# A change to a kernel

A Trainium2 kernel in Tile for eight cores. Each change is traced through the code before it is run; then its result is given, and at the end why.

## The inputs

From the reference program:

~~~python
D_MODEL = 1024
BATCH = 1
SEQ = 512
DEPTH = 2
N_MIXERS = 2
N_Q_HEADS = 8
N_KV_HEADS = 2
HEAD_DIM = D_MODEL // N_Q_HEADS
Q_PER_KV = N_Q_HEADS // N_KV_HEADS
ROT_DIM = HEAD_DIM // 4
ROPE_THETA = 500000.0
WINDOW = 128
BLOCK = 128
D_RNN = 3 * D_MODEL // 2
N_RNN_BLOCKS = 16
RNN_BLOCK_W = D_RNN // N_RNN_BLOCKS
CONV_W = 4
CONV_LEFT = 2
LRU_C = 8.0
D_FF = 4 * D_MODEL
DN_ALPHA = (2.0 * DEPTH) ** 0.25
DN_BETA = (8.0 * DEPTH) ** -0.25
LN_EPS = 1e-5
ADA_INIT = 0.5
N_ATTN_LAYERS = (DEPTH + N_MIXERS - 1) // N_MIXERS
N_RNN_LAYERS = DEPTH // N_MIXERS
kernel_name = "hybrid_swa_rglru_adaln_deepnorm_encoder"
_drawn_inputs = setup_float32
def setup_float32(seed: int = 0) -> dict:
    key = jax.random.key(0)
    ks = jax.random.split(key, 24)
    nrm = lambda k, shape, s: jax.random.normal(k, shape, jnp.float32) * s
    u = jax.random.uniform(ks[17], (N_RNN_LAYERS, 2, D_RNN), jnp.float32, 0.9, 0.999)
    s_lam = u ** (1.0 / LRU_C)
    lam = jnp.log(s_lam) - jnp.log1p(-s_lam)
    return {
        "x": nrm(ks[0], (BATCH, SEQ, D_MODEL), 1.0),
        "c": nrm(ks[1], (BATCH, D_MODEL), 1.0),
        "ada_w": nrm(ks[2], (DEPTH, 2, D_MODEL, 3 * D_MODEL), ADA_INIT * D_MODEL ** -0.5),
        "ada_b": nrm(ks[3], (DEPTH, 2, 3 * D_MODEL), 0.01),
        "ln_g": 1.0 + nrm(ks[4], (DEPTH, 2, D_MODEL), 0.02),
        "ln_b": nrm(ks[5], (DEPTH, 2, D_MODEL), 0.02),
        "attn_w_in": nrm(ks[6], (N_ATTN_LAYERS, D_MODEL, (N_Q_HEADS + 2 * N_KV_HEADS) * HEAD_DIM), D_MODEL ** -0.5),
        "attn_w_out": nrm(ks[7], (N_ATTN_LAYERS, N_Q_HEADS * HEAD_DIM, D_MODEL), DN_BETA * (N_Q_HEADS * HEAD_DIM) ** -0.5),
        "attn_sinks": nrm(ks[8], (N_ATTN_LAYERS, N_Q_HEADS), 1.0),
        "rnn_w_in": nrm(ks[9], (N_RNN_LAYERS, D_MODEL, 2 * D_RNN), D_MODEL ** -0.5),
        "rnn_conv_w": nrm(ks[10], (N_RNN_LAYERS, CONV_W, D_RNN), CONV_W ** -0.5),
        "rnn_conv_b": nrm(ks[11], (N_RNN_LAYERS, D_RNN), 0.01),
        "rnn_w_a": nrm(ks[12], (N_RNN_LAYERS, 2, N_RNN_BLOCKS, RNN_BLOCK_W, RNN_BLOCK_W), RNN_BLOCK_W ** -0.5),
        "rnn_b_a": nrm(ks[13], (N_RNN_LAYERS, 2, D_RNN), 0.01),
        "rnn_w_x": nrm(ks[14], (N_RNN_LAYERS, 2, N_RNN_BLOCKS, RNN_BLOCK_W, RNN_BLOCK_W), RNN_BLOCK_W ** -0.5),
        "rnn_b_x": nrm(ks[15], (N_RNN_LAYERS, 2, D_RNN), 0.01),
        "rnn_lam": lam,
        "rnn_w_out": nrm(ks[16], (N_RNN_LAYERS, D_RNN, D_MODEL), DN_BETA * D_RNN ** -0.5),
        "mlp_w1": nrm(ks[18], (DEPTH, D_MODEL, D_FF), D_MODEL ** -0.5),
        "mlp_w2": nrm(ks[19], (DEPTH, D_FF, D_MODEL), DN_BETA * D_FF ** -0.5),
    }
def setup_float32(seed=0):
    import zlib
    import numpy as np
    out = dict(_drawn_inputs(seed))
    spreads = {}
    factors = {'attn_sinks': 8.0, 'rnn_conv_b': 3.113, 'rnn_b_a': 64.0, 'rnn_b_x': 30.086}
    for name, (base, spread) in spreads.items():
        noise = np.random.default_rng([zlib.crc32(name.encode()), seed]).standard_normal(out[name].shape)
        drawn = base * np.exp(spread * noise) if base else spread * noise
        out[name] = __import__('jax').numpy.asarray(drawn.astype(out[name].dtype))
    for name, factor in factors.items():
        out[name] = (out[name] * factor).astype(out[name].dtype)
    return out
def setup_inputs():
    return {k: jnp.asarray(v).astype(jnp.bfloat16) for k, v in setup_float32(0).items()}
~~~

## The kernel

This version passes the check below. Lines that stand in the diff are not repeated here, as marked.

~~~python
import numpy as np
import ml_dtypes
import concourse.bass as bass
from concourse import mybir
BF = mybir.dt.bfloat16
F32 = mybir.dt.float32
AF = mybir.ActivationFunctionType
OP = mybir.AluOpType
AX = ("core_a", "core_b", "hbm")
GROUPS = [list(range(8))]
# ... lines 11 to 16 stand in the diff
        "ada_b": (None, None, AX),
        "rnn_conv_w": (None, None, AX),
        "rnn_conv_b": (None, AX),
        "rnn_w_a": (None, None, AX, None, None),
        "rnn_b_a": (None, None, AX),
        "rnn_w_x": (None, None, AX, None, None),
        "rnn_b_x": (None, None, AX),
        "rnn_lam": (None, None, AX),
        "mlp_w1": (None, None, AX),
        "mlp_w2": (None, AX, None),
    }
def _tables():
    mask = np.full((8, 128, 384), NEG, np.float32)
    cs = np.zeros((8, 32, 896), np.float32)
    inv = 500000.0 ** (-np.arange(0, 32, 2, dtype=np.float64) / 32)
    for r in range(8):
        q = 64 * r + np.arange(64)
        k = 128 * (r // 4) + np.arange(384)
        ok = np.abs(q[:, None] - k[None, :]) <= 128
        m = np.where(ok, 0.0, NEG)
        mask[r, :64] = m
        mask[r, 64:] = m
        for pos, o in ((k, 0), (q, 768)):
            ang = (pos[None, :] * inv[:, None]).astype(np.float32)
            n = len(pos)
            cs[r, 0:16, o:o + n] = np.cos(ang)
            cs[r, 16:32, o:o + n] = np.cos(ang)
            cs[r, 0:16, o + n:o + 2 * n] = np.sin(ang)
            cs[r, 16:32, o + n:o + 2 * n] = np.sin(ang)
    const = np.zeros((128, 160), np.float32)
    const[:, :128] = np.eye(128)
    for i in range(16):
        const[16 + i, 128 + i] = -1.0
        const[i, 128 + 16 + i] = 1.0
    b = ml_dtypes.bfloat16
    return mask.astype(b), cs.astype(b), const.astype(b)
def kernel(tc, ins, outs):
    nc = tc.nc
    mask_np, cs_np, const_np = _tables()
    mask_d = nc.inline_tensor(mask_np, name="mask_tab")
    cs_d = nc.inline_tensor(cs_np, name="cs_tab")
    const_d = nc.inline_tensor(const_np, name="const_tab")
    V, S, P, T = nc.vector, nc.scalar, nc.gpsimd, nc.tensor
    with tc.sbuf_pool(name="w", bufs=1) as wp, tc.sbuf_pool(name="a", bufs=1) as ap, \
# ... lines 61 to 137 stand in the diff
        T.transpose(pv[:, 0:84], vt1[:], const[0:84, 0:84])
        vec = ap.tile([128, 84], F32, name="vec")
        V.tensor_copy(vec[:], pv[:, 0:84])
        th = ap.tile([128, 8], F32, name="th")
        S.activation(th[:], vec[:, 0:8], AF.Tanh, scale=0.5)
        hc = ap.tile([128, 8], F32, name="hc")
        V.tensor_scalar(hc[:], vec[:, 0:8], 0.5, None, op0=OP.mult)
        sc = ap.tile([128, 8], BF, name="sc")
        V.scalar_tensor_tensor(sc[:], th[:], 1.0, hc[:], op0=OP.add, op1=OP.mult)
        def ada_gemv(i, dst):
            pt = ps()
            for j in range(3):
                for k in range(8):
                    T.matmul(pt[:, j:j + 1], aw[:, i, k, j * 128:(j + 1) * 128], sc[:, k:k + 1],
# ... lines 152 to 160 stand in the diff
            for c2 in range(2):
                c = cp * 2 + c2
                for i in range(3):
                    T.transpose(px[:, c2 * 512 + i * 128:c2 * 512 + (i + 1) * 128],
                                xw[:, i, c * 128:(c + 1) * 128], ident)
            pxs.append(px)
        pxo = ps(BF, 1024)
        for c in range(8):
            T.transpose(pxo[:, c * 64:(c + 1) * 64], xo[:, c * 128:(c + 1) * 128], const[0:64, 0:64])
        Ms = [ap.tile([128, 24], F32, name=f"M{s}c") for s in range(4)]
        P1 = [ap.tile([128, 24], F32, name=f"P1{s}") for s in range(4)]
        Av = [ap.tile([128, 8], F32, name=f"A{s}") for s in range(4)]
# ... lines 173 to 179 stand in the diff
            sca, shf = P1[0][:, 8 + c:9 + c], Ms[0][:, c:c + 1]
            if c % 2 == 0:
                S.activation(hT[:, c, :], src, AF.Identity, bias=shf, scale=sca)
            else:
                V.tensor_scalar(hT[:, c, :], src, sca, shf, op0=OP.mult, op1=OP.add)
# ... lines 185 to 192 stand in the diff
            for k in range(8):
                T.matmul(pk[:, 0:384], wkv[:, k, g * 128:(g + 1) * 128], hT[:, k, :], start=(k == 0), stop=(k == 7))
            S.activation(kT[:, g, :], pk[:, 0:384], AF.Copy)
        vv = ap.tile([128, 3, 256], BF, name="vv")
        for i in range(3):
            pk = ps()
            for k in range(8):
                T.matmul(pk[:, 0:256], hT[:, k, i * 128:(i + 1) * 128], wkv[:, k, 256:512], start=(k == 0), stop=(k == 7))
            S.activation(vv[:, i, :], pk[:, 0:256], AF.Copy)
        for g in range(2):
            pr = ps()
            T.matmul(pr[0:32, 0:384], perm, kT[0:32, g, :], start=True, stop=True)
            t1 = ap.tile([32, 384], F32, name="rk1", tag="rt", bufs=2)
            t2 = ap.tile([32, 384], F32, name="rk2", tag="rt", bufs=2)
            V.tensor_tensor(t1[:], pr[0:32, 0:384], cs[:, 384:768], op=OP.mult)
            V.tensor_tensor(t2[:], kT[0:32, g, :], cs[:, 0:384], op=OP.mult)
            V.tensor_tensor(kT[0:32, g, :], t1[:], t2[:], op=OP.add)
        pq = ps()
        for h in range(8):
            for k in range(8):
                T.matmul(pq[:, h * 64:(h + 1) * 64], wq[:, k, h * 128:(h + 1) * 128], ho[:, k, :],
                         start=(k == 0), stop=(k == 7))
        qT = ap.tile([128, 8, 64], BF, name="qT")
        qf = qT[:].rearrange("p h t -> p (h t)")
        S.activation(qf, pq[:], AF.Copy, scale=128.0 ** -0.5)
        pr = ps()
        T.matmul(pr[0:32, :], perm, qf[0:32, :], start=True, stop=True)
        t1 = ap.tile([32, 8, 64], F32, name="rq1", tag="rt", bufs=2)
        t2 = ap.tile([32, 8, 64], F32, name="rq2", tag="rt", bufs=2)
        cq = cs[:, 768:832].unsqueeze(1).to_broadcast([32, 8, 64])
        sq_ = cs[:, 832:896].unsqueeze(1).to_broadcast([32, 8, 64])
# ... lines 224 to 229 stand in the diff
        mx = ap.tile([128, 4], F32, name="mx")
        nm = ap.tile([128, 4], F32, name="nm")
        sm = ap.tile([128, 4], F32, name="sm")
        es = ap.tile([128, 4], F32, name="es")
        rc = ap.tile([128, 4], F32, name="rc")
        Pb = ap.tile([128, 4, 384], BF, name="Pb")
        dg = ap.tile([128, 4, 128], BF, name="dg")
        for j in range(4):
            s_ = ps()
            T.matmul(s_[:, 0:384], ident, mask[:], start=True, stop=False)
            T.matmul(s_[:, 0:384], qf[:, j * 128:(j + 1) * 128], kT[:, j // 2, :], start=False, stop=True)
            V.reduce_max(mx[:, j:j + 1], s_[:, 0:384], axis=mybir.AxisListType.X)
            V.tensor_scalar(nm[:, j:j + 1], mx[:, j:j + 1], sk[:, j:j + 1], -1.0, op0=OP.max, op1=OP.mult)
            S.activation(Pb[:, j, :], s_[:, 0:384], AF.Exp, bias=nm[:, j:j + 1], accum_out=sm[:, j:j + 1])
            S.activation(es[:, j:j + 1], sk[:, j:j + 1], AF.Exp, bias=nm[:, j:j + 1])
            V.tensor_tensor(rc[:, j:j + 1], sm[:, j:j + 1], es[:, j:j + 1], op=OP.add)
            V.reciprocal(rc[:, j:j + 1], rc[:, j:j + 1])
            V.tensor_scalar(dg[:, j, :], ident, rc[:, j:j + 1], None, op0=OP.mult)
        PT = ap.tile([128, 3, 512], BF, name="PT")
        pts = [ps() for _ in range(3)]
        for j in range(4):
            for i in range(3):
                T.matmul(pts[i][:, j * 128:(j + 1) * 128], Pb[:, j, i * 128:(i + 1) * 128], dg[:, j, :], start=True, stop=True)
        for i in range(3):
            if i == 1:
                S.activation(PT[:, i, :], pts[i][:], AF.Copy)
            else:
                V.tensor_copy(PT[:, i, :], pts[i][:])
        po = ps()
        for g in range(2):
            for i in range(3):
                T.matmul(po[:, g * 256:(g + 1) * 256], vv[:, i, g * 128:(g + 1) * 128], PT[:, i, g * 256:(g + 1) * 256],
# ... lines 262 to 404 stand in the diff
            P.tensor_tensor(z2[:], z2[:], z[:], op=OP.mult)
# ... lines 406 to 464 stand in the diff
~~~

## The check

Each version is built for the chip and then run in the instruction-level simulator with its race detector on. The run must end, and the outputs must be finite and agree with the reference within bounds. A version can fail by a data race, a semaphore race, a deadlock, NaN or inf, wrong values, a read of memory that it has not written, or a refusal by the build. The simulator fills memory that was never written with NaN and refuses most reads of bytes that still belong to an earlier tile. Tile gives a tile its slot at its first write; tiles of one tag take their slots in the order in which the code first writes them, while other ready work may be reordered; a deadlock over slots is found when the kernel is built.

## Change 1, to the kernel above

~~~diff
--- before.py
+++ after.py
@@ -11,6 +11,8 @@
 ALPHA = 4.0 ** 0.25
 EPS = 1e-5
 NEG = -1e30
+DEP = mybir.DependencyInfo(mybir.DependencyClass.Sync, mybir.DependencyReason.DATA)
+ET = mybir.EngineType
 def input_shard_spec():
     return {
         "ada_w": (None, None, None, AX),
@@ -61,77 +63,81 @@
             tc.psum_pool(name="ps", bufs=8) as pp:
         def ps(dt=F32, n=512):
             return pp.tile([128, n], dt, name="ps", tag="ps")
-        def exchange(dst, src, **kw):
-            with tc.collective(replica_groups=GROUPS, shared_outs=[dst], sems=1) as cc:
-                (recv,) = cc.sems
-                inc = cc.remote_dma_broadcast_einops(dst, src, remote_sem=recv, **kw)
-                cc.wait_inc(recv, inc, acquire=[dst])
+        M0 = ap.tile([128, 8, 3], F32, name="M0")
+        M1 = ap.tile([128, 8, 3], F32, name="M1")
+        M2 = ap.tile([128, 8, 6], F32, name="M2")
+        hx = [[ap.tile([128, 8, 8, 32], BF, name=f"hx{i}{x}") for x in range(2)] for i in range(2)]
+        ad = [[ap.tile([128, 8, 4, 32], BF, name=f"ad{x}{q}") for q in range(2)] for x in range(2)]
+        yall = ap.tile([96, 8, 128], BF, name="yall")
+        oall = [ap.tile([128, 8, 256], BF, name=f"oall{x}") for x in range(2)]
+        shared = [M0[:], M1[:], M2[:], yall[:]] + [t[:] for p in hx + ad + [oall] for t in p]
+        ccx = tc.collective(replica_groups=GROUPS, shared_outs=shared, sems=20)
+        cc = ccx.__enter__()
+        sems = list(cc.sems)
+        def exchange(dst, src, acq=None, **kw):
+            recv = sems.pop(0)
+            inc = cc.remote_dma_broadcast_einops(dst, src, remote_sem=recv, **kw)
+            t = cc.last_trigger
+            cc.wait_inc(recv, inc, acquire=[dst if acq is None else acq])
+            return t
+        def gate(d, after):
+            tc.add_manual_dep(d.ins, after.ins.name, DEP, reason="pace")
         pid = nc.sync.partition_id()
         vt1 = ap.tile([84, 128], BF, name="vt1")
         vt2 = ap.tile([22, 96], BF, name="vt2")
         const = ap.tile([128, 160], BF, name="const")
         ident = const[:, 0:128]
         perm = const[0:32, 128:160]
+        aw = wp.tile([128, 4, 8, 384], BF, name="aw", tag="aw")
+        aw_src = ins["ada_w"].rearrange("l h (k p) n -> (l h) p k n", p=128)
+        nc.sync.dma_start(out=aw[:, 0], in_=aw_src[0])
+        nc.scalar.dma_start(out=vt1[0:8, :], in_=ins["c"].rearrange("b (k p) -> (b k) p", p=128))
         nc.scalar.dma_start(out=const[:], in_=const_d[:])
-        nc.scalar.dma_start(out=vt1[0:8, :], in_=ins["c"].rearrange("b (k p) -> (b k) p", p=128))
         nc.scalar.dma_start(out=vt1[72:84, :], in_=ins["ada_b"].rearrange("l h (k p) -> (l h k) p", p=128))
         nc.scalar.dma_start(out=vt1[8:40, :], in_=ins["ln_g"].rearrange("l h (k p) -> (l h k) p", p=128))
         nc.scalar.dma_start(out=vt1[40:72, :], in_=ins["ln_b"].rearrange("l h (k p) -> (l h k) p", p=128))
-        aw = wp.tile([128, 4, 8, 384], BF, name="aw", tag="aw")
-        aw_src = ins["ada_w"].rearrange("l h (k p) n -> (l h) p k n", p=128)
-        nc.sync.dma_start(out=aw[:, 0], in_=aw_src[0])
-        xw = ap.tile([128, 3, 1024], BF, name="xw", tag="asrc")
+        nc.scalar.dma_start(out=vt2[0:8, :], in_=ins["rnn_conv_w"].rearrange("l j (b p) -> (l j b) p", p=96))
+        nc.scalar.dma_start(out=vt2[8:10, :], in_=ins["rnn_conv_b"].rearrange("l (b p) -> (l b) p", p=96))
+        nc.scalar.dma_start(out=vt2[10:14, :], in_=ins["rnn_b_a"].rearrange("l d (b p) -> (l d b) p", p=96))
+        nc.scalar.dma_start(out=vt2[14:18, :], in_=ins["rnn_b_x"].rearrange("l d (b p) -> (l d b) p", p=96))
+        nc.scalar.dma_start(out=vt2[18:22, :], in_=ins["rnn_lam"].rearrange("l d (b p) -> (l d b) p", p=96))
+        sk8 = ap.tile([128, 8], BF, name="sk8")
+        nc.scalar.dma_start(out=sk8[:], in_=ins["attn_sinks"][0:1, :].to_broadcast([128, 8]))
+        xw = ap.tile([128, 3, 1024], BF, name="xw", tag="xw")
         xo = ap.tile([64, 1024], BF, name="xo")
         x2 = ins["x"].rearrange("b s d -> (b s) d")
         win_off = nc.s_assert_within(pid >> 2, 0, 1) * 128
         for i in range(3):
             nc.sync.dma_start(out=xw[:, i, :], in_=x2[bass.ds(win_off + i * 128, 128), :])
         nc.sync.dma_start(out=xo[:], in_=x2[bass.ds(pid * 64, 64), :])
-        wkv = wp.tile([128, 8, 512], BF, name="wkv")
-        wq = wp.tile([128, 8, 1024], BF, name="wq", tag="wq")
-        win_src = ins["attn_w_in"].rearrange("l (k p) n -> p (l k) n", p=128)
-        nc.sync.dma_start(out=wkv[:], in_=win_src[:, :, 1024:1536])
         cs = ap.tile([32, 896], BF, name="cs")
         mask = ap.tile([128, 384], BF, name="mask")
         nc.sync.dma_start(out=cs[:], in_=cs_d[bass.ds(pid, 1), :, :].rearrange("o p f -> (o p) f"))
         nc.sync.dma_start(out=mask[:], in_=mask_d[bass.ds(pid, 1), :, :].rearrange("o p f -> (o p) f"))
-        for j in range(2):
-            nc.sync.dma_start(out=wq[:, :, j * 512:(j + 1) * 512], in_=win_src[:, :, j * 512:(j + 1) * 512])
-        sk8 = ap.tile([128, 8], BF, name="sk8")
-        nc.scalar.dma_start(out=sk8[:], in_=ins["attn_sinks"].to_broadcast([128, 8]) if False else bass_bcast(ins["attn_sinks"]))
+        wkv = wp.tile([128, 8, 512], BF, name="wkv")
+        wq = wp.tile([128, 8, 1024], BF, name="wq", tag="wq")
         wo = wp.tile([128, 8, 1024], BF, name="wo", tag="wo")
+        win_src = ins["attn_w_in"].rearrange("l (k p) n -> p (l k) n", p=128)
         wo_src = ins["attn_w_out"].rearrange("l (k p) n -> p (l k) n", p=128)
-        for j in range(2):
-            nc.sync.dma_start(out=wo[:, :, j * 512:(j + 1) * 512], in_=wo_src[:, :, j * 512:(j + 1) * 512])
-        for i in range(1, 4):
-            nc.sync.dma_start(out=aw[:, i], in_=aw_src[i])
         w1 = [wp.tile([128, 8, 512], BF, name="w1a")]
         w2 = [wp.tile([128, 4, 1024], BF, name="w2a")]
         w1_src = ins["mlp_w1"].rearrange("l (k p) n -> l p k n", p=128)
         w2_src = ins["mlp_w2"].rearrange("l (k p) n -> l p k n", p=128)
-        nc.sync.dma_start(out=w1[0][:], in_=w1_src[0])
-        nc.sync.dma_start(out=w2[0][:], in_=w2_src[0])
         ri = wp.tile([128, 8, 2, 192], BF, name="ri")
         ri_src = ins["rnn_w_in"].rearrange("l (k p) (g n) -> p (l k) g n", p=128, g=2)
-        for g in range(2):
-            nc.sync.dma_start(out=ri[:, :, g, :], in_=ri_src[:, :, g, bass.ds(pid * 192, 192)])
         wa = wp.tile([96, 2, 2, 2, 96], BF, name="wa")
-        nc.scalar.dma_start(out=wa[:, 0], in_=ins["rnn_w_a"].rearrange("l d n i j -> i (l d) n j"))
-        nc.scalar.dma_start(out=wa[:, 1], in_=ins["rnn_w_x"].rearrange("l d n i j -> i (l d) n j"))
-        nc.scalar.dma_start(out=vt2[0:8, :], in_=ins["rnn_conv_w"].rearrange("l j (b p) -> (l j b) p", p=96))
-        nc.scalar.dma_start(out=vt2[8:10, :], in_=ins["rnn_conv_b"].rearrange("l (b p) -> (l b) p", p=96))
-        nc.scalar.dma_start(out=vt2[10:14, :], in_=ins["rnn_b_a"].rearrange("l d (b p) -> (l d b) p", p=96))
-        nc.scalar.dma_start(out=vt2[14:18, :], in_=ins["rnn_b_x"].rearrange("l d (b p) -> (l d b) p", p=96))
-        nc.scalar.dma_start(out=vt2[18:22, :], in_=ins["rnn_lam"].rearrange("l d (b p) -> (l d b) p", p=96))
-        ros = [wp.tile([96, 8, 1024], BF, name=f"ro{j}", tag=["wq", "wo"][j]) for j in range(2)]
         ro_src = ins["rnn_w_out"].rearrange("l (k p) n -> p (l k) n", p=96)
-        for j in range(2):
-            nc.sync.dma_start(out=ros[j][:], in_=ro_src[:, 8 * j:8 * j + 8, :])
-        w12 = wp.tile([128, 8192], BF, name="w12", tag="aw")
-        w1.append(w12[:, 0:4096].rearrange("p (k n) -> p k n", k=8))
-        w2.append(w12[:, 4096:8192].rearrange("p (k n) -> p k n", k=4))
-        nc.sync.dma_start(out=w1[1], in_=w1_src[1])
-        nc.sync.dma_start(out=w2[1], in_=w2_src[1])
+        def load_attn(after):
+            ds = [nc.sync.dma_start(out=wkv[:], in_=win_src[:, :, 1024:1536])]
+            for j in range(2):
+                ds.append(nc.sync.dma_start(out=wq[:, :, j * 512:(j + 1) * 512], in_=win_src[:, :, j * 512:(j + 1) * 512]))
+            ds.append(nc.sync.dma_start(out=aw[:, 1], in_=aw_src[1]))
+            for d in ds:
+                gate(d, after)
+        def load_wo(after):
+            for j in range(2):
+                gate(nc.sync.dma_start(out=wo[:, :, j * 512:(j + 1) * 512], in_=wo_src[:, :, j * 512:(j + 1) * 512]), after)
+            gate(nc.sync.dma_start(out=w1[0][:], in_=w1_src[0]), after)
         ones = ap.tile([128, 128], BF, name="ones")
         V.memset(ones[:], 1.0 / 1024)
         pv = ps(BF, 1024)
@@ -152,9 +158,30 @@
                              start=(k == 0), stop=(k == 7))
             V.tensor_tensor(dst, pt[:, 0:3], vec[:, 72 + 3 * i:75 + 3 * i], op=OP.add)
         m0s = ap.tile([128, 3], F32, name="m0s")
-        M0 = ap.tile([128, 8, 3], F32, name="M0")
         ada_gemv(0, m0s[:])
-        exchange(M0[:], m0s[:], repeat="R p f -> S p R f")
+        trig = exchange(M0[:], m0s[:], repeat="R p f -> S p R f")
+        load_attn(trig)
+        pv2 = ps(BF, 1024)
+        T.transpose(pv2[0:96, 0:22], vt2[:], const[0:22, 0:22])
+        vr = ap.tile([96, 22], F32, name="vr")
+        V.tensor_copy(vr[:], pv2[0:96, 0:22])
+        ba = ap.tile([96, 8], F32, name="ba")
+        V.tensor_scalar(ba[:], vr[:, 10:18], 0.5, None, op0=OP.mult)
+        sp = ap.tile([96, 4], F32, name="sp")
+        spa = ap.tile([96, 4], F32, name="spa")
+        lamr = vr[:, 18:22]
+        S.activation(spa[:], lamr, AF.Abs)
+        S.activation(spa[:], spa[:], AF.Exp, scale=-1.0)
+        S.activation(spa[:], spa[:], AF.Ln, bias=1.0)
+        V.tensor_scalar(sp[:], lamr, -1.0, 0.0, op0=OP.mult, op1=OP.max)
+        V.tensor_tensor(sp[:], sp[:], spa[:], op=OP.add)
+        sp2 = ap.tile([96, 4], F32, name="sp2")
+        nsp4 = ap.tile([96, 4], F32, name="nsp4")
+        V.tensor_scalar(sp2[:], sp[:], 2.0, None, op0=OP.mult)
+        V.tensor_scalar(nsp4[:], sp[:], -4.0, None, op0=OP.mult)
+        dcw = ap.tile([96, 8, 96], BF, name="dcw")
+        for i in range(8):
+            V.tensor_scalar(dcw[:, i, :], const[0:96, 0:96], vr[:, i:i + 1], None, op0=OP.mult)
         pxs = []
         for cp in range(4):
             px = ps(BF, 1024)
@@ -173,7 +200,7 @@
         Bv = [ap.tile([128, 8], F32, name=f"B{s}") for s in range(4)]
         V.tensor_copy(Ms[0][:], M0[:].rearrange("p r j -> p (r j)"))
         V.tensor_scalar(P1[0][:], Ms[0][:], 1.0, None, op0=OP.add)
-        hT = ap.tile([128, 8, 384], BF, name="hT", tag="adst")
+        hT = ap.tile([128, 8, 384], BF, name="hT")
         ho = ap.tile([128, 8, 64], BF, name="ho")
         for c in range(8):
             src = pxs[c // 2][:, (c % 2) * 512:(c % 2) * 512 + 384]
@@ -185,8 +212,9 @@
         for c in range(8):
             sca, shf = P1[0][:, 8 + c:9 + c], Ms[0][:, c:c + 1]
             V.tensor_scalar(ho[:, c, :], pxo[:, c * 64:(c + 1) * 64], sca, shf, op0=OP.mult, op1=OP.add)
-        ax = [ap.tile([128, 8, 64], F32, name=f"ax{s}", tag="ax", bufs=2) for s in range(1)]
-        S.activation(ax[0][:].rearrange("p c t -> p (c t)"), pxo[:, 0:512], AF.Copy, scale=ALPHA)
+        ax = [ap.tile([128, 8, 32], F32, name=f"ax{x}") for x in range(2)]
+        for x in range(2):
+            S.activation(ax[x][:], pxo[:, 0:512].rearrange("p (c t) -> p c t", c=8)[:, :, 32 * x:32 * x + 32], AF.Copy, scale=ALPHA)
         kT = ap.tile([128, 2, 384], BF, name="kT")
         for g in range(2):
             pk = ps()
@@ -224,6 +252,10 @@
         V.tensor_tensor(t1[:], pr[0:32, :].rearrange("p (h t) -> p h t", h=8), sq_, op=OP.mult)
         V.tensor_tensor(t2[:], qT[0:32, :, :], cq, op=OP.mult)
         V.tensor_tensor(qT[0:32, :, :], t1[:], t2[:], op=OP.add)
+        m1s = ap.tile([128, 3], F32, name="m1s")
+        ada_gemv(1, m1s[:])
+        trig = exchange(M1[:], m1s[:], repeat="R p f -> S p R f")
+        load_wo(trig)
         sk = ap.tile([128, 4], F32, name="sk")
         V.tensor_copy(sk[0:64, :], sk8[0:64, 0::2])
         V.tensor_copy(sk[64:128, :], sk8[64:128, 1::2])
@@ -262,143 +294,224 @@
                          start=(i == 0), stop=(i == 2))
         oT = ap.tile([128, 8, 64], BF, name="oT")
         S.activation(oT[:].rearrange("p h t -> p (h t)"), po[:], AF.Copy)
-        py = ps()
-        for c in range(8):
-            for k in range(8):
-                T.matmul(py[:, c * 64:(c + 1) * 64], wo[:, k, c * 128:(c + 1) * 128], oT[:, k, :],
-                         start=(k == 0), stop=(k == 7))
-        m1s = ap.tile([128, 9], F32, name="m1s")
-        M1 = ap.tile([128, 8, 9], F32, name="M1")
-        for i in range(3):
-            ada_gemv(i + 1, m1s[:, 3 * i:3 * i + 3])
-        exchange(M1[:], m1s[:], repeat="R p f -> S p R f")
         gs = lambda s: vec[:, 8 + 8 * s:16 + 8 * s]
         bs = lambda s: vec[:, 40 + 8 * s:48 + 8 * s]
         ag = ap.tile([128, 32], F32, name="ag")
         ab = ap.tile([128, 32], F32, name="ab")
-        P.tensor_scalar(ag[:], vec[:, 8:40], ALPHA, None, op0=OP.mult)
-        P.tensor_scalar(ab[:], vec[:, 40:72], ALPHA, None, op0=OP.mult)
-        for s in range(1, 4):
-            P.tensor_copy(Ms[s][:].rearrange("p (r j) -> p r j", j=3), M1[:, :, 3 * s - 3:3 * s])
-            P.tensor_scalar(P1[s][:], Ms[s][:], 1.0, None, op0=OP.add)
-            P.tensor_tensor(Av[s][:], gs(s - 1), P1[s][:, 8:16], op=OP.mult)
-            P.tensor_tensor(Bv[s][:], bs(s - 1), P1[s][:, 8:16], op=OP.mult)
-            P.tensor_tensor(Bv[s][:], Bv[s][:], Ms[s][:, 0:8], op=OP.add)
+        V.tensor_scalar(ag[:], vec[:, 8:40], ALPHA, None, op0=OP.mult)
+        V.tensor_scalar(ab[:], vec[:, 40:72], ALPHA, None, op0=OP.mult)
+        def mods(s, src):
+            V.tensor_copy(Ms[s][:].rearrange("p (r j) -> p r j", j=3), src)
+            V.tensor_scalar(P1[s][:], Ms[s][:], 1.0, None, op0=OP.add)
+            V.tensor_tensor(Av[s][:], gs(s - 1), P1[s][:, 8:16], op=OP.mult)
+            V.tensor_tensor(Bv[s][:], bs(s - 1), P1[s][:, 8:16], op=OP.mult)
+            V.tensor_tensor(Bv[s][:], Bv[s][:], Ms[s][:, 0:8], op=OP.add)
+        mods(1, M1[:])
+        py = ps()
+        for c in range(8):
+            for k in range(8):
+                T.matmul(py[:, c * 64:(c + 1) * 64], wo[:, k, c * 128:(c + 1) * 128], oT[:, k, :],
+                         start=(k == 0), stop=(k == 7))
         def bc(a):
-            return a.unsqueeze(2).to_broadcast([128, 8, 64])
-        def flat(t):
-            return t[:].rearrange("p c t -> p (c t)")
-        def ln_stage(s, py, gated):
-            v = ap.tile([128, 8, 64], BF, name="v")
-            p3 = py[:].rearrange("p (c t) -> p c t", c=8)
+            return a.unsqueeze(2).to_broadcast([128, 8, 32])
+        def bt(a):
+            return a.unsqueeze(1).to_broadcast([128, 8, 32])
+        def half(a, x):
+            return a[:].rearrange("p (c h t) -> p c h t", c=8, h=2)[:, :, x, :]
+        def ln_v(s, x, p3, gated):
+            v = ap.tile([128, 8, 32], BF, name="v", bufs=2)
             if gated:
-                V.tensor_tensor(flat(v), py[:], flat(ax[s]), op=OP.add)
+                V.tensor_tensor(v[:], p3, ax[x][:], op=OP.add)
             else:
-                t = ap.tile([128, 8, 64], F32, name="tg", tag="f2", bufs=2)
+                t = ap.tile([128, 8, 32], F32, name="tg", tag="f2", bufs=2)
                 V.tensor_tensor(t[:], p3, bc(P1[s][:, 16:24]), op=OP.mult)
-                V.tensor_tensor(v[:], t[:], ax[s][:], op=OP.add)
-            sq = ap.tile([128, 8, 64], BF, name="sq")
-            S.activation(flat(sq), flat(v), AF.Square)
+                V.tensor_tensor(v[:], t[:], ax[x][:], op=OP.add)
+            sq = ap.tile([128, 8, 32], BF, name="sq", bufs=2)
+            S.activation(sq[:], v[:], AF.Square)
+            return v, sq
+        def ln_stat(v, sq):
             pst = ps()
             for c in range(8):
-                T.matmul(pst[:, 0:64], ones[:], v[:, c, :], start=(c == 0), stop=(c == 7))
+                T.matmul(pst[:, 0:32], ones[:], v[:, c, :], start=(c == 0), stop=(c == 7))
             for c in range(8):
-                T.matmul(pst[:, 64:128], ones[:], sq[:, c, :], start=(c == 0), stop=(c == 7))
-            m2 = ap.tile([128, 64], F32, name="m2")
-            S.activation(m2[:], pst[:, 0:64], AF.Square)
-            xc = ap.tile([128, 8, 64], F32, name="xc", tag="f2", bufs=2)
-            V.tensor_tensor(xc[:], v[:], pst[:, 0:64].unsqueeze(1).to_broadcast([128, 8, 64]), op=OP.subtract)
-            rs = ap.tile([128, 64], F32, name="rs")
-            V.tensor_tensor(rs[:], pst[:, 64:128], m2[:], op=OP.subtract)
+                T.matmul(pst[:, 32:64], ones[:], sq[:, c, :], start=(c == 0), stop=(c == 7))
+            return pst
+        def ln_norm(v, pst):
+            m2 = ap.tile([128, 32], F32, name="m2", bufs=2)
+            S.activation(m2[:], pst[:, 0:32], AF.Square)
+            xc = ap.tile([128, 8, 32], F32, name="xc", tag="f2", bufs=2)
+            V.tensor_tensor(xc[:], v[:], bt(pst[:, 0:32]), op=OP.subtract)
+            rs = ap.tile([128, 32], F32, name="rs", bufs=2)
+            V.tensor_tensor(rs[:], pst[:, 32:64], m2[:], op=OP.subtract)
             V.tensor_scalar(rs[:], rs[:], 0.0, EPS, op0=OP.max, op1=OP.add)
             S.activation(rs[:], rs[:], AF.Sqrt)
             V.reciprocal(rs[:], rs[:])
-            xh = ap.tile([128, 8, 64], BF, name="xh")
-            V.tensor_tensor(xh[:], xc[:], rs[:].unsqueeze(1).to_broadcast([128, 8, 64]), op=OP.mult)
-            if s == 3:
-                return xh
-            h = ap.tile([128, 8, 64], BF, name="h")
+            xh = ap.tile([128, 8, 32], BF, name="xh", bufs=2)
+            V.tensor_tensor(xh[:], xc[:], bt(rs[:]), op=OP.mult)
+            return xh
+        def affine(out, xh, a, b):
             for c in range(8):
-                if c % 2 == 0:
-                    S.activation(h[:, c, :], xh[:, c, :], AF.Identity, bias=Bv[s + 1][:, c:c + 1], scale=Av[s + 1][:, c:c + 1])
+                if c % 3 == 0:
+                    S.activation(out[:, c, :], xh[:, c, :], AF.Identity, bias=b[:, c:c + 1], scale=a[:, c:c + 1])
                 else:
-                    V.tensor_scalar(h[:, c, :], xh[:, c, :], Av[s + 1][:, c:c + 1], Bv[s + 1][:, c:c + 1], op0=OP.mult, op1=OP.add)
-            ta = ap.tile([128, 8, 64], F32, name="ta", tag="f2", bufs=2)
-            P.tensor_tensor(ta[:], xh[:], bc(ag[:, 8 * s:8 * s + 8]), op=OP.mult)
-            ax.append(ap.tile([128, 8, 64], F32, name=f"ax{s + 1}", tag="ax", bufs=2))
-            P.tensor_tensor(ax[s + 1][:], ta[:], bc(ab[:, 8 * s:8 * s + 8]), op=OP.add)
-            hall = ap.tile([128, 8, 8, 64], BF, name="hall", bufs=2)
-            exchange(hall[:].rearrange("p r c t -> p r (c t)"), flat(h), repeat="R p f -> S p R f")
-            return hall
-        def mlp(l, hall):
-            gT = ap.tile([128, 4, 512], BF, name="gT")
+                    V.tensor_scalar(out[:, c, :], xh[:, c, :], a[:, c:c + 1], b[:, c:c + 1], op0=OP.mult, op1=OP.add)
+        def ln_send(s, x, xh):
+            h = ap.tile([128, 8, 32], BF, name="h", bufs=2)
+            affine(h, xh, Av[s + 1], Bv[s + 1])
+            dst = hx[s % 2][x]
+            trig = exchange(dst[:].rearrange("p r c t -> p r (c t)"), h[:].rearrange("p c t -> p (c t)"),
+                            repeat="R p f -> S p R f")
+            ta = ap.tile([128, 8, 32], F32, name="ta", bufs=2)
+            V.tensor_tensor(ta[:], xh[:], bc(ag[:, 8 * s:8 * s + 8]), op=OP.mult)
+            V.tensor_tensor(ax[x][:], ta[:], bc(ab[:, 8 * s:8 * s + 8]), op=OP.add)
+            return trig
+        gT = {}
+        asr = {}
+        def w1_m(l, x, m):
+            hh = hx[0][x]
+            if m == 0:
+                gT[x] = ap.tile([128, 4, 256], BF, name=f"gT{x}")
+            pg = ps()
+            for k in range(8):
+                mm = T.matmul(pg[:, 0:256], w1[l][:, k, m * 128:(m + 1) * 128], hh[:, :, k, :], start=(k == 0), stop=(k == 7))
+            rl = ap.tile([128, 256], BF, name="rl", bufs=2)
+            S.activation(rl[:], pg[:, 0:256], AF.Relu)
+            V.tensor_tensor(gT[x][:, m, :], rl[:], rl[:], op=OP.mult)
+            return mm
+        def w2_c(l, x, c):
+            if c % 4 == 0:
+                asr[x, c // 4] = ap.tile([128, 8, 4, 32], BF, name=f"as{x}{c // 4}")
+            py = ps()
             for m in range(4):
-                pg = ps()
-                for k in range(8):
-                    T.matmul(pg[:], w1[l][:, k, m * 128:(m + 1) * 128], hall[:, :, k, :], start=(k == 0), stop=(k == 7))
-                rl = ap.tile([128, 512], BF, name="rl", bufs=2)
-                S.activation(rl[:], pg[:], AF.Relu)
-                V.tensor_tensor(gT[:, m, :], rl[:], rl[:], op=OP.mult)
-            asrc = ap.tile([128, 8, 8, 64], BF, name="asrc")
-            for c in range(8):
-                py = ps()
-                for m in range(4):
-                    T.matmul(py[:], w2[l][:, m, c * 128:(c + 1) * 128], gT[:, m, :], start=(m == 0), stop=(m == 3))
-                g1 = P1[2 * l + 1][:, 16 + c:17 + c]
-                pyv = py[:].rearrange("p (s t) -> p s t", s=8)
-                if c % 2 == 0:
-                    S.activation(asrc[:, :, c, :], pyv, AF.Copy, scale=g1)
-                else:
-                    V.tensor_scalar(asrc[:, :, c, :], pyv, g1, None, op0=OP.mult)
-            adst = ap.tile([128, 8, 512], BF, name="adst")
-            exchange(adst[:], asrc[:].rearrange("p s c t -> p s (c t)"), rearrange="R p S f -> S p R f")
+                mm = T.matmul(py[:, 0:256], w2[l][:, m, c * 128:(c + 1) * 128], gT[x][:, m, :], start=(m == 0), stop=(m == 3))
+            g1 = P1[2 * l + 1][:, 16 + c:17 + c]
+            pyv = py[:, 0:256].rearrange("p (s t) -> p s t", s=8)
+            dst = asr[x, c // 4][:, :, c % 4, :]
+            if c % 2 == 0:
+                S.activation(dst, pyv, AF.Copy, scale=g1)
+            else:
+                V.tensor_scalar(dst, pyv, g1, None, op0=OP.mult)
+            if c % 4 == 3:
+                q = c // 4
+                exchange(ad[x][q][:].rearrange("p r c t -> p r (c t)"), asr[x, q][:].rearrange("p r c t -> p r (c t)"),
+                         rearrange="R p S f -> S p R f")
+            return mm
+        def rs_sum(x):
             py = ps()
-            for r in range(8):
-                T.matmul(py[:], ident, adst[:, r, :], start=(r == 0), stop=(r == 7))
-            return py
-        hall = ln_stage(0, py, False)
-        py = mlp(0, hall)
-        hall = ln_stage(1, py, True)
-        pv2 = ps(BF, 1024)
-        T.transpose(pv2[0:96, 0:22], vt2[:], const[0:22, 0:22])
-        vr = ap.tile([96, 22], F32, name="vr")
-        V.tensor_copy(vr[:], pv2[0:96, 0:22])
-        ba = ap.tile([96, 8], F32, name="ba")
-        V.tensor_scalar(ba[:], vr[:, 10:18], 0.5, None, op0=OP.mult)
-        sp = ap.tile([96, 4], F32, name="sp")
-        spa = ap.tile([96, 4], F32, name="spa")
-        lamr = vr[:, 18:22]
-        S.activation(spa[:], lamr, AF.Abs)
-        S.activation(spa[:], spa[:], AF.Exp, scale=-1.0)
-        S.activation(spa[:], spa[:], AF.Ln, bias=1.0)
-        V.tensor_scalar(sp[:], lamr, -1.0, 0.0, op0=OP.mult, op1=OP.max)
-        V.tensor_tensor(sp[:], sp[:], spa[:], op=OP.add)
-        sp2 = ap.tile([96, 4], F32, name="sp2")
-        nsp4 = ap.tile([96, 4], F32, name="nsp4")
-        V.tensor_scalar(sp2[:], sp[:], 2.0, None, op0=OP.mult)
-        V.tensor_scalar(nsp4[:], sp[:], -4.0, None, op0=OP.mult)
-        dcw = ap.tile([96, 8, 96], BF, name="dcw")
-        for i in range(8):
-            P.tensor_scalar(dcw[:, i, :], const[0:96, 0:96], vr[:, i:i + 1], None, op0=OP.mult)
-        yT = ap.tile([96, 8, 2, 64], BF, name="yT")
+            for q in range(2):
+                for r in range(8):
+                    T.matmul(py[:, q * 128:(q + 1) * 128], ident, ad[x][q][:, r].rearrange("p c t -> p (c t)"),
+                             start=(r == 0), stop=(r == 7))
+            return py[:, 0:256].rearrange("p (c t) -> p c t", c=8)
+        for x in range(2):
+            v, sq = ln_v(0, x, half(py, x), False)
+            xh = ln_norm(v, ln_stat(v, sq))
+            trig = ln_send(0, x, xh)
+        gate(nc.sync.dma_start(out=w2[0][:], in_=w2_src[0]), trig)
+        sched = tc.manual_schedule(engines={ET.PE, ET.Pool})
+        sched.__enter__()
+        for m in range(4):
+            mm = w1_m(0, 0, m)
+            if m == 0:
+                for i in (2, 3):
+                    gate(nc.sync.dma_start(out=aw[:, i], in_=aw_src[i]), mm)
+        for c in range(8):
+            mm = w2_c(0, 0, c)
+        for g in range(2):
+            gate(nc.sync.dma_start(out=ri[:, :, g, :], in_=ri_src[:, :, g, bass.ds(pid * 192, 192)]), mm)
+        gate(nc.sync.dma_start(out=wa[:, 0], in_=ins["rnn_w_a"].rearrange("l d n i j -> i (l d) n j")), mm)
+        gate(nc.sync.dma_start(out=wa[:, 1], in_=ins["rnn_w_x"].rearrange("l d n i j -> i (l d) n j")), mm)
+        w1_m(0, 1, 0)
+        w1_m(0, 1, 1)
+        v, sq = ln_v(1, 0, rs_sum(0), True)
+        w1_m(0, 1, 2)
+        pst = ln_stat(v, sq)
+        m2s = ap.tile([128, 6], F32, name="m2s")
+        for i in range(2):
+            ada_gemv(i + 2, m2s[:, 3 * i:3 * i + 3])
+        exchange(M2[:], m2s[:], repeat="R p f -> S p R f")
+        mods(2, M2[:, :, 0:3])
+        mods(3, M2[:, :, 3:6])
+        w1_m(0, 1, 3)
+        xh = ln_norm(v, pst)
+        trig = ln_send(1, 0, xh)
+        for c in range(8):
+            mm = w2_c(0, 1, c)
+        ros = [wp.tile([96, 8, 1024], BF, name=f"ro{j}", tag=["wq", "wo"][j]) for j in range(2)]
+        zps = [ap.tile([96, 516], BF, name=f"zp{b}") for b in range(2)]
+        zg = [ap.tile([96, 512], F32, name=f"zg{b}") for b in range(2)]
         for b in range(2):
+            V.memset(zps[b][:, 0:2], 0.0)
+            V.memset(zps[b][:, 514:516], 0.0)
+        def th_view(a, x):
+            return a.rearrange("p (r h t) -> p r h t", h=2, t=32)[:, :, x, :]
+        def rnn_in(x, g, b):
             pz = ps()
             for k in range(8):
-                T.matmul(pz[0:96, :], ri[:, k, 0, b * 96:(b + 1) * 96], hall[:, :, k, :], start=(k == 0), stop=(k == 7))
-            zp = ap.tile([96, 516], BF, name="zp", bufs=2)
-            P.memset(zp[:, 0:2], 0.0)
-            P.memset(zp[:, 514:516], 0.0)
-            S.activation(zp[:, 2:514], pz[0:96, :], AF.Copy)
+                mm = T.matmul(pz[0:96, 0:256], ri[:, k, g, b * 96:(b + 1) * 96], hx[1][x][:, :, k, :], start=(k == 0), stop=(k == 7))
+            src = pz[0:96, 0:256].rearrange("p (r t) -> p r t", r=8)
+            if g == 0:
+                S.activation(th_view(zps[b][:, 2:514], x), src, AF.Copy)
+            else:
+                V.tensor_copy(th_view(zg[b][:], x), src)
+            return mm
+        rnn_in(0, 0, 0)
+        rnn_in(0, 0, 1)
+        v, sq = ln_v(1, 1, rs_sum(1), True)
+        rnn_in(0, 1, 0)
+        pst = ln_stat(v, sq)
+        rnn_in(0, 1, 1)
+        xh = ln_norm(v, pst)
+        trig = ln_send(1, 1, xh)
+        for j in range(2):
+            gate(nc.sync.dma_start(out=ros[j][:], in_=ro_src[:, 8 * j:8 * j + 8, :]), trig)
+        w12 = wp.tile([128, 8192], BF, name="w12", tag="aw")
+        w1.append(w12[:, 0:4096].rearrange("p (k n) -> p k n", k=8))
+        w2.append(w12[:, 4096:8192].rearrange("p (k n) -> p k n", k=4))
+        gate(nc.sync.dma_start(out=w1[1], in_=w1_src[1]), trig)
+        gate(nc.sync.dma_start(out=w2[1], in_=w2_src[1]), trig)
+        yT = ap.tile([96, 8, 2, 64], BF, name="yT")
+        xrs = []
+        for b in range(2):
+            rnn_in(1, 0, b)
+        for b in range(2):
             pc = ps()
             for j in range(4):
-                T.matmul(pc[0:96, :], dcw[:, j * 2 + b, :], zp[:, j:j + 512], start=(j == 0), stop=(j == 3))
+                T.matmul(pc[0:96, :], dcw[:, j * 2 + b, :], zps[b][:, j:j + 512], start=(j == 0), stop=(j == 3))
             xr = ap.tile([96, 512], BF, name="xr", bufs=2)
             S.activation(xr[:], pc[0:96, :], AF.Identity, bias=vr[:, 8 + b:9 + b])
-            pz = ps()
-            for k in range(8):
-                T.matmul(pz[0:96, :], ri[:, k, 1, b * 96:(b + 1) * 96], hall[:, :, k, :], start=(k == 0), stop=(k == 7))
-            z = ap.tile([96, 512], F32, name="z", bufs=2)
-            S.activation(z[:], pz[0:96, :], AF.Copy)
+            xrs.append(xr)
+        pri = {}
+        def gates(b, d):
+            pr = ps()
+            T.matmul(pr[0:96, :], wa[:, 0, d, b, :], xrs[b][:], start=True, stop=True)
+            pi = ps()
+            T.matmul(pi[0:96, :], wa[:, 1, d, b, :], xrs[b][:], start=True, stop=True)
+            pri[b, d] = (pr, pi)
+        gates(0, 0)
+        gates(0, 1)
+        rnn_in(1, 1, 0)
+        rnn_in(1, 1, 1)
+        gates(1, 0)
+        gates(1, 1)
+        sched.__exit__(None, None, None)
+        tt = {}
+        for b in range(2):
+            for d in range(2):
+                q = d * 2 + b
+                pr, pi = pri[b, d]
+                tr = ap.tile([96, 512], F32, name="tr", bufs=2)
+                S.activation(tr[:], pr[0:96, :], AF.Tanh, bias=ba[:, q:q + 1], scale=0.5)
+                ti = ap.tile([96, 512], F32, name=f"ti{q}")
+                S.activation(ti[:], pi[0:96, :], AF.Tanh, bias=ba[:, 4 + q:5 + q], scale=0.5)
+                a = ap.tile([96, 512], F32, name=f"aa{q}")
+                S.activation(a[:], tr[:], AF.Exp, bias=nsp4[:, q:q + 1], scale=nsp4[:, q:q + 1])
+                tz = ap.tile([96, 512], F32, name=f"tz{q}")
+                S.activation(tz[:], tr[:], AF.Tanh, bias=sp2[:, q:q + 1], scale=sp2[:, q:q + 1])
+                V.scalar_tensor_tensor(ti[:], ti[:], 1.0, xrs[b][:], op0=OP.add, op1=OP.mult)
+                V.scalar_tensor_tensor(ti[:], a[:], 1.0, ti[:], op0=OP.add, op1=OP.mult)
+                tt[b, d] = (a, ti, tz)
+            z = zg[b]
             z2 = ap.tile([96, 512], F32, name="z2", bufs=2)
             P.tensor_tensor(z2[:], z[:], z[:], op=OP.mult)
             P.tensor_scalar(z2[:], z2[:], 0.044715 * 0.7978845608028654, 0.7978845608028654, op0=OP.mult, op1=OP.add)
@@ -406,59 +519,63 @@
             S.activation(z2[:], z2[:], AF.Tanh)
             P.tensor_scalar(z2[:], z2[:], 0.5, 0.5, op0=OP.mult, op1=OP.add)
             P.tensor_tensor(z[:], z2[:], z[:], op=OP.mult)
+        for b in range(2):
             hs = []
             for d in range(2):
-                q = d * 2 + b
-                pr = ps()
-                T.matmul(pr[0:96, :], wa[:, 0, d, b, :], xr[:], start=True, stop=True)
-                pi = ps()
-                T.matmul(pi[0:96, :], wa[:, 1, d, b, :], xr[:], start=True, stop=True)
-                tr = ap.tile([96, 512], F32, name="tr", bufs=2)
-                S.activation(tr[:], pr[0:96, :], AF.Tanh, bias=ba[:, q:q + 1], scale=0.5)
-                ti = ap.tile([96, 512], F32, name="ti", bufs=2)
-                S.activation(ti[:], pi[0:96, :], AF.Tanh, bias=ba[:, 4 + q:5 + q], scale=0.5)
-                a = ap.tile([96, 512], F32, name="aa", bufs=2)
-                S.activation(a[:], tr[:], AF.Exp, bias=nsp4[:, q:q + 1], scale=nsp4[:, q:q + 1])
-                tz = ap.tile([96, 512], F32, name="tz", bufs=2)
-                S.activation(tz[:], tr[:], AF.Tanh, bias=sp2[:, q:q + 1], scale=sp2[:, q:q + 1])
+                a, ti, tz = tt[b, d]
                 S.activation(tz[:], tz[:], AF.Sqrt, scale=0.25)
-                V.scalar_tensor_tensor(ti[:], ti[:], 1.0, xr[:], op0=OP.add, op1=OP.mult)
-                V.scalar_tensor_tensor(ti[:], a[:], 1.0, ti[:], op0=OP.add, op1=OP.mult)
                 V.tensor_tensor(ti[:], ti[:], tz[:], op=OP.mult)
-                hh = ap.tile([96, 512], F32, name=f"hh{d}", bufs=2)
                 if d == 0:
-                    V.tensor_tensor_scan(hh[:], a[:], ti[:], 0.0, op0=OP.mult, op1=OP.add)
+                    V.tensor_tensor_scan(tz[:], a[:], ti[:], 0.0, op0=OP.mult, op1=OP.add)
                 else:
-                    V.tensor_tensor_scan(hh[:, ::-1], a[:, ::-1], ti[:, ::-1], 0.0, op0=OP.mult, op1=OP.add)
-                hs.append(hh)
+                    V.tensor_tensor_scan(tz[:, ::-1], a[:, ::-1], ti[:, ::-1], 0.0, op0=OP.mult, op1=OP.add)
+                hs.append(tz)
             V.tensor_tensor(hs[0][:], hs[0][:], hs[1][:], op=OP.add)
             V.tensor_tensor(yT[:, :, b, :], hs[0][:].rearrange("p (s t) -> p s t", s=8),
-                            z[:].rearrange("p (s t) -> p s t", s=8), op=OP.mult)
-        yall = ap.tile([96, 8, 128], BF, name="yall")
+                            zg[b][:].rearrange("p (s t) -> p s t", s=8), op=OP.mult)
         exchange(yall[:], yT[:].rearrange("p s b t -> p s (b t)"), rearrange="R p S f -> S p R f")
         py = ps()
         for c in range(8):
             for k in range(16):
                 T.matmul(py[:, c * 64:(c + 1) * 64], ros[k // 8][:, k % 8, c * 128:(c + 1) * 128],
                          yall[:, k // 2, (k % 2) * 64:(k % 2) * 64 + 64], start=(k == 0), stop=(k == 15))
-        hall = ln_stage(2, py, False)
-        py = mlp(1, hall)
-        xh = ln_stage(3, py, True)
-        of = ap.tile([128, 8, 64], BF, name="of")
-        for c in range(8):
-            g, b = gs(3)[:, c:c + 1], bs(3)[:, c:c + 1]
-            if c % 2 == 0:
-                S.activation(of[:, c, :], xh[:, c, :], AF.Identity, bias=b, scale=g)
-            else:
-                V.tensor_scalar(of[:, c, :], xh[:, c, :], g, b, op0=OP.mult, op1=OP.add)
-        pf = ps(BF, 1024)
-        for c in range(8):
-            T.transpose(pf[0:64, c * 128:(c + 1) * 128], of[:, c, :], ident)
-        ot = ap.tile([64, 1024], BF, name="ot")
-        S.activation(ot[:, 0:512], pf[0:64, 0:512], AF.Copy)
-        V.tensor_copy(ot[:, 512:1024], pf[0:64, 512:1024])
-        oall = wp.tile([64, 8, 1024], BF, name="oall", tag="wq")
-        exchange(oall[:], ot[:], repeat="R p f -> S p R f")
-        nc.sync.dma_start(out=outs[0].rearrange("b (r p) d -> p (b r) d", p=64), in_=oall[:])
-def bass_bcast(t):
-    return t[0:1, :].partition_broadcast(128) if hasattr(t[0:1, :], "partition_broadcast") else t[0:1, :].to_broadcast([128, 8])
+        for x in range(2):
+            v, sq = ln_v(2, x, half(py, x), False)
+            xh = ln_norm(v, ln_stat(v, sq))
+            ln_send(2, x, xh)
+        def finish(x, xh):
+            of = ap.tile([128, 8, 32], BF, name="of", bufs=2)
+            affine(of, xh, gs(3), bs(3))
+            pf = ps(BF, 1024)
+            for c in range(8):
+                j = c // 2
+                T.transpose(pf[32 * j:32 * j + 32, (c % 2) * 128:(c % 2) * 128 + 128], of[:, c, :], ident, tile_position=(0, 32 * j))
+            ot = ap.tile([128, 256], BF, name="ot", bufs=2)
+            V.tensor_copy(ot[:], pf[:, 0:256])
+            exchange(oall[x][:], ot[:], repeat="R p f -> S p R f")
+            for j in range(4):
+                nc.sync.dma_start(out=outs[0].rearrange("b (r h t) (j f) -> (b h) j t r f", h=2, t=32, j=4)[x, j],
+                                  in_=oall[x][32 * j:32 * j + 32, :, :])
+        sched = tc.manual_schedule(engines={ET.PE, ET.Pool})
+        sched.__enter__()
+        for m in range(4):
+            w1_m(1, 0, m)
+        for c in range(8):
+            w2_c(1, 0, c)
+        w1_m(1, 1, 0)
+        w1_m(1, 1, 1)
+        v, sq = ln_v(3, 0, rs_sum(0), True)
+        w1_m(1, 1, 2)
+        pst = ln_stat(v, sq)
+        w1_m(1, 1, 3)
+        xh = ln_norm(v, pst)
+        for c in range(4):
+            w2_c(1, 1, c)
+        finish(0, xh)
+        for c in range(4, 8):
+            w2_c(1, 1, c)
+        v, sq = ln_v(3, 1, rs_sum(1), True)
+        xh = ln_norm(v, ln_stat(v, sq))
+        finish(1, xh)
+        sched.__exit__(None, None, None)
+        ccx.__exit__(None, None, None)
~~~

### Trace

1. The diff, hunk by hunk.
- Header: adds `DEP` and `ET`.
- Setup: allocates `M0`, `M1`, `M2`, four `hx`, four `ad`, `yall` and two `oall` up front. One collective has `sems=20`. Loads are reordered and held back by `gate`. `xw` moves from tag "asrc" to its own tag.
- After the first GEMV: the `vt2` transpose and the `sp`/`dcw` work move forward.
- `hT` loses tag "adst"; `ax` becomes two 32-token halves.
- Before the softmax: `m1s`, the `M1` exchange and `load_wo`.
- Main body: LN, MLP and recurrent stages are split into halves `x`, with `gT`, `asr`, `zps`, `zg`, per-`q` `ti`/`aa`/`tz`, and manual order on PE and Pool.
- Tail: `finish` with column-tiled transposes, `oall` halves and eight output DMAs.

2. Semaphores: does `sems.pop(0)` run out? Calls are M0 1, M1 1, layer-0 `h` 2, layer-0 `ad` 4, M2 1, `ln_send(1)` 2, `yall` 1, `ln_send(2)` 2, layer-1 `ad` 4, `finish` 2. The sum is 20, equal to `sems=20`. Each exchange has its own semaphore, so no wait can be met by another exchange's increments.

3. Reuse of `hx[s % 2]`: can a peer's `s=2` write land in `hx[0]` during reads by `w1_m(0, ...)`? A peer sends `s=2` only after `wait_inc` on `yall`, which counts all eight cores. Each core's `yall` send depends on `gates`, and PE order is fixed there, with `w1_m(0,1,3)` before `rnn_in` before `gates`. The Trainium skill states that MATMULs start and complete in program order, so the old reads are over. For `ad`, the layer-1 send follows `ln_send(1)` from every core, itself after that core's `rs_sum`. Ordered.

4. Index checks. `hh[:, :, k, :]` is [128, 8, 32], 256 columns, into `pg[:, 0:256]`. `asr[x, q][:, :, c % 4, :]` is [128, 8, 32] and matches `pyv`. For c=0, 4 and 7 the quarter is 0, 1, 1, and the sends happen at c=3 and c=7. `rs_sum` puts q at columns 0 and 128, so channel c sits at 32c, as `(c t)` reads it. `th_view` places r, half, t at 64r+32h+t, the token order. In `finish`, c=5 gives j=2, rows 64 to 95, columns 128 to 255, which is feature 640 onward. The output view `(j f)` with f=256 agrees.

5. `tile_position=(0, 32 * j)`: K=128 rows from partition 0, 32 output partitions at 0, 32, 64, 96. The column tile equals the output's start partition, as required. Nothing accumulates in that bank. Legal on the printed operands.

6. PSUM slots, 8 of one bank each. Worst stretch: `gates(0,0)` and `gates(0,1)` hold four tiles, two `rnn_in` tiles come and go through `V.tensor_copy`, then four more. The eight `pri` tiles fill exactly 8 slots, and their ACT readers need no further PE tile. No cycle here. SBUF tag order: `ros` follows the last reads of `wq` and `wo`; `w12` follows `ada_gemv(3)`, the last reader of `aw`. Also without a cycle.

7. First writers. `vt1` rows 0:8, 8:40, 40:72, 72:84 are all loaded, as are the 22 rows of `vt2`. `zps` gets columns 0:2, 514:516 and both halves before the convolution reads 0:515. `mods(2)` and `mods(3)` stand before `ln_send(1)` and `ln_send(2)`. Covered.

8. SBUF: many tiles lost their sharing. Does the total still fit? Here a tag owns its slots in the pool, and both pools are open for the whole kernel. The Trainium skill puts usable space at about 208 KiB per partition (212,992 B) and physical at 224 KiB (229,376 B).
Pool `w`: aw 24,576, wkv 8,192, wq 16,384, wo 16,384, w1a 8,192, w2a 8,192, ri 6,144, wa 1,536. Sum 89,600, unchanged by the diff, since `ro`, `w12` and the old `oall` reuse tags.

9. Pool `a`, after the change.
- Shared outputs: M0+M1+M2 384, hx 4 x 4,096 = 16,384, ad 4 x 2,048 = 8,192, yall 2,048, oall 2 x 4,096 = 8,192. Sum 35,200.
- Front: vt1, vt2, const 768; xw 6,144; xo 2,048; cs 1,792; mask 768; `ones`, `vec` and small tiles about 700; vr, ba and sp group about 184; dcw 1,536; Ms, P1, Av, Bv 1,024; hT 6,144; ho 1,024; ax 2,048. About 24,180.
- Attention: kT and vv 3,072, rt 4,096, qT 1,024, statistics about 110, Pb 3,072, dg 1,024, PT 3,072, oT 1,024. About 16,494, running 40,674.
- LN: ag, ab 256; v 1,024; sq 1,024; f2 2,048; m2 and rs 512; xh 1,024; h 1,024; ta 2,048. Sum 8,960, running 49,634.
- MLP: gT 4,096, as 8,192, rl 1,024, m2s 24. Running 62,970.
- Recurrent: zp 2,064, zg 4,096, yT 2,048, xr 2,048, tr 4,096, ti 8,192, aa 8,192, tz 8,192, z2 4,096. Sum 43,024, running 105,994.
- Tail: of 1,024, ot 1,024. Running 108,042.
Total: 89,600 + 35,200 + 108,042 = 232,842 B, some 19,850 B above usable space and about 3,466 B above physical.

10. Is the accounting sound against the passing version? There: asrc 8,192 (holding xw), adst 8,192 (holding hT), hall 16,384, front tiles about 10,000, ax 4,096, attention about 16,400, LN about 8,960, gT 4,096, rl 2,048, yT and yall 4,096, of and ot 3,072, xr and zp 4,112, z 4,096, tr/ti/aa/tz 16,384, hh 8,192, z2 4,096. With `w` this is about 212,000 B, just below 212,992. The same method puts the passing code narrowly inside the limit, so it does not overcount grossly. The growth comes from hT 6,144 and xw 6,144 standing alone, `oall` 8,192 outside "wq", and `ti`, `aa`, `tz` going from two slots each to four tiles each (+12,288). Savings such as `hh` (-8,192) and half-size LN tiles do not cover it. Omitted lines are common to both versions and can only add.

11. Remaining places. `gate` orders loads after instructions that stand earlier in code and do not need those loads: `wkv` after the M0 trigger, `ri` after `w2_c(0,0,7)`. No cycle. The meaning of `cc.last_trigger` and the argument order of `add_manual_dep` inside the builder are not shown.

12. Weighing. Data flow, semaphore count, cross-core reuse and PSUM slots all close. The one fault that follows from printed sizes is space: about 227 KiB per partition demanded where about 208 KiB is usable, met at slot allocation before any run. The residual doubt is whether the builder could overlap slots of different tags. The forecast is a build refusal for lack of SBUF.

Verdict before the run: the build refuses it (chance of passing: 17 in 100).

### Result

The version was refused by the build.

~~~text
ValueError: Not enough space for pool "a" with 140.1875 kb per partition, max_allocated=0 in MemoryType.SB. There was 120.34375 kb per partition left
Pool allocated at kernel.py:70
~~~

## Trying a fix

Step 9 found this fault: its 143,242 B for pool "a" is the message's 140.1875 KiB within rounding, against 120.34375 left beside "w". A repair must free 19.84375 KiB; the twelve ti, aa and tz tiles, 24 KiB, fit the dead wkv, w1a and w2a slots.

~~~diff
--- before.py
+++ after.py
@@ -115,11 +115,11 @@
         nc.sync.dma_start(out=cs[:], in_=cs_d[bass.ds(pid, 1), :, :].rearrange("o p f -> (o p) f"))
         nc.sync.dma_start(out=mask[:], in_=mask_d[bass.ds(pid, 1), :, :].rearrange("o p f -> (o p) f"))
-        wkv = wp.tile([128, 8, 512], BF, name="wkv")
+        wkv = wp.tile([128, 8, 512], BF, name="wkv", tag="wkv")
         wq = wp.tile([128, 8, 1024], BF, name="wq", tag="wq")
         wo = wp.tile([128, 8, 1024], BF, name="wo", tag="wo")
         win_src = ins["attn_w_in"].rearrange("l (k p) n -> p (l k) n", p=128)
         wo_src = ins["attn_w_out"].rearrange("l (k p) n -> p (l k) n", p=128)
-        w1 = [wp.tile([128, 8, 512], BF, name="w1a")]
-        w2 = [wp.tile([128, 4, 1024], BF, name="w2a")]
+        w1 = [wp.tile([128, 8, 512], BF, name="w1a", tag="w1a")]
+        w2 = [wp.tile([128, 4, 1024], BF, name="w2a", tag="w2a")]
         w1_src = ins["mlp_w1"].rearrange("l (k p) n -> l p k n", p=128)
         w2_src = ins["mlp_w2"].rearrange("l (k p) n -> l p k n", p=128)
@@ -497,4 +497,7 @@
         sched.__exit__(None, None, None)
         tt = {}
+        ti4 = wp.tile([96, 4, 512], F32, name="ti4", tag="wkv")
+        aa4 = wp.tile([96, 4, 512], F32, name="aa4", tag="w1a")
+        tz4 = wp.tile([96, 4, 512], F32, name="tz4", tag="w2a")
         for b in range(2):
             for d in range(2):
@@ -503,9 +506,9 @@
                 tr = ap.tile([96, 512], F32, name="tr", bufs=2)
                 S.activation(tr[:], pr[0:96, :], AF.Tanh, bias=ba[:, q:q + 1], scale=0.5)
-                ti = ap.tile([96, 512], F32, name=f"ti{q}")
+                ti = ti4[:, q, :]
                 S.activation(ti[:], pi[0:96, :], AF.Tanh, bias=ba[:, 4 + q:5 + q], scale=0.5)
-                a = ap.tile([96, 512], F32, name=f"aa{q}")
+                a = aa4[:, q, :]
                 S.activation(a[:], tr[:], AF.Exp, bias=nsp4[:, q:q + 1], scale=nsp4[:, q:q + 1])
-                tz = ap.tile([96, 512], F32, name=f"tz{q}")
+                tz = tz4[:, q, :]
                 S.activation(tz[:], tr[:], AF.Tanh, bias=sp2[:, q:q + 1], scale=sp2[:, q:q + 1])
                 V.scalar_tensor_tensor(ti[:], ti[:], 1.0, xrs[b][:], op0=OP.add, op1=OP.mult)
~~~

Pool "a" falls by 24 KiB to 116.1875 KiB, below 120.34375, and "w" stays at 87.5 KiB because each new tile is exactly 8,192 B. The old weights are last read by the attention projections, w1_m(0, 1, 3) and w2_c(0, 1, 7), before the new first writes, so no slot cycle arises. The new risk is indexing the slices again; the larger one is a scheduling or cross-core fault that the refusal hid. Chance of passing: 71 in 100.

The patched version passed the check.

The pass confirms that moving 24 KiB from pool "a" to pool "w" lets both fit, that the tag reuse brings no slot deadlock, and that the slices index correctly; the patched version was not run on a chip. It cures the fault for the check and gives up no overlap: the first writes to the reused slots already follow, through `gates`, the matmuls that read the old weights. `xw` and `hT` still hold 12,288 B on their own.

## Why change 1 failed

That each tag keeps its own slots for as long as its pool is open, sized to its largest tile, is a rule of the tile allocator for tiles placed without `offset=`. Without `offset=`, a tile whose last read is past gives nothing back to tiles of other tags. Before the change `tag="asrc"`, `tag="adst"` and `tag="wq"` let dead tiles lend their slots, and `bufs=2` held each of `ti`, `aa` and `tz` to two.

On a chip. The build refuses this version, so no program exists and nothing reaches a chip.

The trace in hindsight. Steps 8 and 9 decided it and hold, with step 10 as the cross-check against the passing kernel. The trace's sum for pool "a" is 310 B under the message's figure. Raising each tile to a multiple of 32 B adds 312 B to the exact raw 143,240 B and closes the gap. The trace's overrun of 19,850 B is therefore 20,320 B, since the message also shows 160 B less room than 208 KiB minus `w`. The refusal settles step 12's doubt: slots of different tags were not overlapped. Step 10's remark on omitted lines is empty, since every line missing from the listing stands in the diff. Its half-size LN tiles are no net saving: steps 9 and 10 both put the LN group at 8,960 B, because `ta` takes the 2,048 B that the smaller `f2` gives up. The pass of the patched version, which leaves the exchanges, the `gate` calls and the PSUM tiles as they were, agrees with steps 2 to 7 and with step 11, whose open point about the builder's arguments raised no fault.

To carry over. When a change gives tiles new names or drops shared tags, add up each SBUF pool per partition from one slot set per tag, with each tile rounded up to a multiple of 32 B, and compare the sum with what the other pools leave.
